# A change to a kernel

A Trainium2 kernel in raw Bass. Each change is traced through the code before it is run; then its result is given, and at the end why.

## The inputs

From the reference program:

~~~python
D_MODEL = 1024
BATCH = 1
SEQ = 512
DEPTH = 1
GRID_W = 64
PLE_DIM = 256
ATT_HEADS = 8
ATT_KV_HEADS = 2
HEAD_DIM = 128
Q_BLOCK = 128
ROPE_THETA = 10000.0
DN_HEADS = 8
DN_DK = 128
DN_DV = 128
CONV_K = 5
CHUNK = 64
EPS = 1e-6
ATT_W = ATT_HEADS * HEAD_DIM
KV_W = ATT_KV_HEADS * HEAD_DIM
DN_KW = DN_HEADS * DN_DK
DN_VW = DN_HEADS * DN_DV
IN_SIZES = (ATT_W, KV_W, KV_W, ATT_W,
            DN_KW, DN_KW, DN_VW, 2 * DN_HEADS, 2 * DN_HEADS, DN_VW,
            D_MODEL, D_MODEL)
IN_W = ATT_W + 2 * KV_W + ATT_W + 2 * DN_KW + DN_VW + 4 * DN_HEADS + DN_VW + 2 * D_MODEL
DEPTH_2 = 2
N_MIXERS = 2
SB_HEADS = 16
SB_HEAD_DIM = D_MODEL // SB_HEADS
DIFF_HEADS = 8
DIFF_HEAD_DIM = D_MODEL // (2 * DIFF_HEADS)
DIFF_V_DIM = 2 * DIFF_HEAD_DIM
ROPE_THETA_2 = 500000.0
ROT_DIM = DIFF_HEAD_DIM // 4
D_FF = -(-8 * D_MODEL // (3 * 256)) * 256
NEG_INF = -1e30
N_SB = (DEPTH_2 + 1) // 2
N_DIFF = DEPTH_2 // 2
_drawn_inputs = setup_inputs
def setup_inputs(seed=0):
    out = dict(first_inputs(seed))
    for name, value in second_inputs(seed + 1).items():
        if name != "x":
            out[name + "_2"] = value
    return out
def setup_inputs(seed=0):
    import zlib
    import numpy as np
    out = dict(_drawn_inputs(seed))
    spreads = {}
    factors = {'q_norm': 8.0,
     'k_norm': 8.0,
     'dn_norm': 3.491,
     'norm_post': 3.733,
     'ple_norm': 4.334,
     'attn_norm_2': 4.256,
     'q_norm_2': 8.0,
     'k_norm_2': 8.0,
     'lambda_q1_2': 4.366,
     'lambda_k1_2': 3.401,
     'lambda_q2_2': 3.251,
     'lambda_k2_2': 8.0,
     'sub_norm_2': 146.119,
     'ffn_norm_2': 4.393}
    for name, (base, spread) in spreads.items():
        noise = np.random.default_rng([zlib.crc32(name.encode()), seed]).standard_normal(out[name].shape)
        drawn = base * np.exp(spread * noise) if base else spread * noise
        out[name] = __import__('jax').numpy.asarray(drawn.astype(out[name].dtype))
    for name, factor in factors.items():
        out[name] = (out[name] * factor).astype(out[name].dtype)
    return out
~~~

## The kernel

This version passes the check below. Parts that the changes do not touch are left out, as marked.

~~~python
import math
from contextlib import ExitStack
import numpy as np
import concourse.bass as bass
from concourse import mybir
F32 = mybir.dt.float32
F32R = mybir.dt.float32r
I32 = mybir.dt.int32
ALU = mybir.AluOpType
ACT = mybir.ActivationFunctionType
AX_X = mybir.AxisListType.X
S = 512
KT = 8
EPS = 1e-6
FFN_TILES = 22
FFN_HALF = 11
LAM_INIT = 0.8 - 0.6 * math.exp(-0.3)
MAGIC = 12582912.0
TWO_PI = 2.0 * math.pi
PI_A = 6.28125
PI_B = 2029.0 / 2 ** 20
PI_C = TWO_PI - PI_A - PI_B
SET_LN_EXP = 6
CONST_NAMES = ["ident", "ones", "blk64", "rot_a", "rot_b", "tri_u", "tri_l", "neg_tri_l", "neg_ones",
               "strict_u", "neg_ge", "neg64"] + [f"lf{s}" for s in range(7)] + [f"lb{s}" for s in range(7)]
VECS = {}
_at = 0
for _n, _w in (("norm_pre", 8), ("norm_post", 8), ("ple_norm", 8), ("attn0", 8), ("attn1", 8), ("ffn0", 8),
               ("ffn1", 8), ("q_norm", 1), ("k_norm", 1), ("dn_norm", 1), ("sub_norm", 1), ("q2", 1), ("k2", 1),
               ("conv", 120), ("a_log", 16), ("dt_bias", 16), ("lq1", 64), ("lk1", 64), ("lq2", 64), ("lk2", 64),
               ("invf", 1)):
    VECS[_n] = (_at, _w)
    _at += _w
NVEC = _at
class Queue:
    def __init__(self, sem):
        self.sem, self.n, self.items, self.waited = sem, 0, [], {}
    def wait(self, *toks):
        for t in toks:
            if t is None:
                continue
            if isinstance(t, (list, tuple)) and not isinstance(t, Tok):
                self.wait(*t)
                continue
            if self.waited.get(id(t.sem), 0) < t.value:
                self.waited[id(t.sem)] = t.value
                self.items.append(("wait", t.sem, t.value))
    def do(self, fn, *after):
        self.wait(*after)
        self.n += 1
        self.items.append(("inc", fn, self.sem, 1))
        return Tok(self.sem, self.n)
    def raw(self, fn, *after):
        self.wait(*after)
        self.items.append(("raw", fn))
    def dma(self, fn, line, *after):
        self.wait(*after)
        line.n += 16
        self.items.append(("inc", fn, line.sem, 16))
        return Tok(line.sem, line.n)
    def emit(self, eng):
        for it in self.items:
            if it[0] == "wait":
                eng.wait_ge(it[1], it[2])
            elif it[0] == "inc":
                it[1](eng).then_inc(it[2], it[3])
            else:
                it[1](eng)
class Tok:
    def __init__(self, sem, value):
        self.sem, self.value = sem, value
class Line:
    def __init__(self, sem):
        self.sem, self.n = sem, 0
class Slot:
    def __init__(self, ap):
        self.ap, self.free = ap, ()
class Ring:
    def __init__(self, aps):
        self.slots, self.i = [Slot(a) for a in aps], -1
    def ready(self):
        return any(s.free is not None for s in self.slots)
    def next(self):
        for _ in self.slots:
            self.i += 1
            s = self.slots[self.i % len(self.slots)]
            if s.free is not None:
                break
        assert s.free is not None, "taken before it was given back"
        free, s.free = s.free, None
        return s, free
def build(nc, wstream, wba, consts, vecs, cossin, pos, xT, pT, outT):
    ctx = ExitStack()
    with ctx:
        def sb(name, shape, dt=F32):
            return ctx.enter_context(nc.sbuf_tensor(name, shape, dt))
        def sem(name):
            return ctx.enter_context(nc.semaphore(name))
        PE, DV, AC, PO, SP = (Queue(sem(n)) for n in ("pe", "dve", "act", "pool", "sp"))
        NRAW, NSPL = 2, 2
        raw = sb("raw", [128, NRAW, 2048])
        spl = sb("spl", [128, NSPL, 2, 2048], F32R)
        x = sb("x", [128, KT, S])
        hh = sb("hh", [128, KT, S], F32R)
        hl = sb("hl", [128, KT, S], F32R)
        cst = sb("cst", [128, len(CONST_NAMES), 128])
        vec = sb("vec", [128, NVEC])
        pad = sb("pad", [128, 2, 520])
        small = sb("small", [128, 640])
        gT = sb("gT", [16, S])
        NA = 40
        with nc.sbuf_tensor("arena", [128, NA, S], F32) as arena:
            pass
        arena_r = sb("arena_r", [128, NA, S], F32R)
        psum = [ctx.enter_context(nc.psum_tensor(f"ps{i}", [128, S], F32)) for i in range(8)]
        def A(i, n=None):
            return arena[:, i, :] if n is None else arena[:, i:i + n, :]
        def R(i):
            return arena_r[:, i, :]
        C = {n: cst[:, i, :] for i, n in enumerate(CONST_NAMES)}
        def V(name, j=0, n=1):
            a = VECS[name][0] + j
            return vec[:, a:a + n]
# ... lines 124 to 126 left out
        def cols(n):
            a = sm_at[0]
            sm_at[0] += n
            assert sm_at[0] <= 640
            return small[:, a:a + n]
        def tt(q, out, a, b, op, *after):
            return q.do(lambda e: e.tensor_tensor(out, a, b, op), *after)
        def ts(q, out, a, s1, s2, op0, op1, *after):
            if s2 is None:
                return q.do(lambda e: e.tensor_scalar(out, a, s1, None, op0), *after)
            return q.do(lambda e: e.tensor_scalar(out, a, s1, s2, op0, op1), *after)
        def stt(out, a, s1, b, op0, op1, *after):
            return DV.do(lambda e: e.scalar_tensor_tensor(out=out, in0=a, scalar=s1, in1=b, op0=op0, op1=op1),
                         *after)
        def act(out, a, func, *after, **kw):
            return AC.do(lambda e: e.activation(out, a, func, **kw), *after)
        def copy(q, out, a, *after):
            if q is AC:
                return AC.do(lambda e: e.activation(out, a, ACT.Copy), *after)
            return q.do(lambda e: e.tensor_copy(out, a), *after)
        def mm(out, lhsT, rhs, start, stop, *after, inc=True):
            f = lambda e: e.matmul(out, lhsT, rhs, start=start, stop=stop, skip_group_check=True)
            return PE.do(f, *after) if inc else PE.raw(f, *after)
        def tr(out, in_, *after, inc=True):
            f = lambda e: e.transpose(out, in_, C["ident"])
            return PE.do(f, *after) if inc else PE.raw(f, *after)
        def split(hi, lo, src, *after):
            t = DV.do(lambda e: e.tensor_copy(hi, src), *after)
            return tt(DV, lo, src, hi.bitcast(F32), ALU.subtract, t)
        l_c = Line(sem("l_c"))
        t_c = [SP.dma(lambda e: e.dma_start(cst[:, :, :], consts), l_c),
               SP.dma(lambda e: e.dma_start(vec[:, :], vecs), l_c)]
# ... lines 159 to 161 left out
        wbr = arena_r[:, 38:40, :].rearrange("p a b -> p (a b)")
        wb_raw, wb_hi, wb_lo = wb[:, 0:256], wbr[:, 256:512], wbr[:, 512:768]
        t_wb = SP.dma(lambda e: e.dma_start(wb_raw, wba), l_x)
        t_cs = SP.dma(lambda e: e.dma_start(A(12, 2), cossin), l_x)
        t_const = t_c[-1]
        t_load = t_cs
        t_pad = DV.do(lambda e: e.memset(pad[:, :, :], 0.0))
        t_eps = DV.do(lambda e: e.memset(eps, EPS))
        AC.raw(lambda e: e.add_instruction(mybir.InstLoadActFuncSet(
            name=nc.get_next_instruction_name(), act_func_set_id=SET_LN_EXP)))
        n_pairs = wstream.shape[0]
        lines = [Line(sem(f"l_w{i}")) for i in range(NRAW)]
        dma_tok, split_tok = {}, {}
        raw_free = [()] * NRAW
        spl_free = [()] * NSPL
        def load_pair(p):
            i = p % NRAW
            dma_tok[p] = SP.dma(lambda e: e.dma_start(raw[:, i, :], wstream[p]), lines[i], raw_free[i])
        def split_pair(p):
            if p >= n_pairs:
                return
            i, j = p % NRAW, p % NSPL
            DV.wait(dma_tok[p], spl_free[j])
            last = None
            for a in range(2):
                c = slice(a * 1024, a * 1024 + 1024)
                last = split(spl[:, j, 0, c], spl[:, j, 1, c], raw[:, i, c])
            split_tok[p] = raw_free[i] = last
            if p + NRAW < n_pairs:
                load_pair(p + NRAW)
# ... lines 192 to 195 left out
        def block():
            p, b = divmod(Stream.blk, 16)
            if b == 5:
                split_pair(p + 1)
            Stream.blk += 1
            j = p % NSPL
            c = slice(b * 128, b * 128 + 128)
            return spl[:, j, 0, c], spl[:, j, 1, c], split_tok[p], b == 15, j
        lanes = {}
        def spawn(lane, gen):
            lanes.setdefault(lane, []).append(gen)
        def step():
            for lane in list(lanes):
                q = lanes[lane]
                if q:
                    try:
                        next(q[0])
                    except StopIteration:
                        q.pop(0)
        def drain(*names):
            n = 0
            while any(lanes.get(k) for k in (names or list(lanes))):
                step()
                n += 1
                assert n < 100000
        class Act_:
            def __init__(self, hi, lo):
                self.hi, self.lo, self.tok = hi, lo, [None] * len(hi)
            def put(self, k, src, *after):
                self.tok[k] = split(self.hi[k], self.lo[k], src, *after)
                return self.tok[k]
        main = Ring([psum[0][:, :], psum[1][:, :]])
        def gemm(a, K, done, ks=None):
            slot, free = main.next()
            PE.wait(free)
            tok = None
            for k in range(K):
                wh, wl, ready, last, j = block()
                f = k == 0
                e = k == K - 1
                mm(slot.ap, wh, a.hi[k], f, False, ready, a.tok[k], inc=False)
                mm(slot.ap, wh, a.lo[k], False, False, inc=False)
                tok = mm(slot.ap, wl, a.hi[k], False, e, inc=last or e)
                if last:
                    spl_free[j] = tok
                if k % 2 == 1 and not e:
                    step()
            done(slot, tok)
            step()
        def gemm_tok(a, done):
# ... lines 246 to 251 left out
            for tb in range(4):
                if tb == 1:
                    split_pair(p + 1)
                slot, free = main.next()
                PE.wait(free)
                c = slice(tb * 128, tb * 128 + 128)
                o = slot.ap[:, 0:256]
# ... lines 259 to 267 left out
        def rstd_from(ps, out, n, *after):
            t = act(out, ps, ACT.Ln, *after, scale=1.0 / n, bias=eps)
            return act(out, out, ACT.Exp, t, scale=-0.5), t
        def sigmoid_(buf, src, *after):
            t = act(buf, src, ACT.Exp, *after, scale=-1.0)
            t = act(buf, buf, ACT.Ln, t, bias=1.0)
            return act(buf, buf, ACT.Exp, t, scale=-1.0)
        class SumSq:
            def __init__(self, acc, tmp):
                self.acc, self.tmp, self.n, self.t_add, self.t_free = acc, tmp, 0, None, [(), ()]
            def add(self, src, *after):
                if self.n == 0:
                    t = act(self.acc, src, ACT.Square, *after)
                    self.t_add = t
                else:
                    i = self.n % 2
                    t = act(self.tmp[i], src, ACT.Square, *after, self.t_free[i])
                    self.t_add = tt(PO, self.acc, self.acc, self.tmp[i], ALU.add, t, self.t_add)
                    self.t_free[i] = self.t_add
                self.n += 1
                return t
            def rstd(self, bank, free, out, n, *after):
                t = mm(bank, C["ones"], self.acc, True, True, self.t_add, free)
                return rstd_from(bank, out, n, t, *after)
# ... lines 292 to 311 left out
        X = [x[:, k, :] for k in range(KT)]
# ... lines 313 to 324 left out
        def rope_gen(key, slot, tok, dst, wcol, ones_m, n, rot_m, cosv, sinv, tmp_ring, aux_ring, after=()):
# ... lines 326 to 344 left out
        def proj_rope(key, dst, wcol):
            def done(slot, tok):
                spawn("rope", rope_gen(key, slot, tok, dst, wcol, C["ones"], 128, C["rot_a"], cosA, sinA,
                                       rope_tmp, aux, (t_load, t_qw)))
            return done
        v_tok = {}
        def v_done(tb, slot, tok):
            t = copy(AC if tb % 2 else DV, vtok[:, tb, :], slot.ap[:, 0:256], tok)
            slot.free = (t,)
            v_tok[tb] = t
        gemm(h, KT, proj_rope("k0", kT[0], V("k_norm")))
        gemm(h, KT, proj_rope("k1", kT[1], V("k_norm")))
        gemm_tok(h, v_done)
        def g3(c):
            return c.rearrange("p (t n) -> p t n", t=4)
        gcol, beta, neg_eg, edec, graw = (cols(64) for _ in range(5))
        gt0, gt1 = cols(64), cols(64)
        eglast = cols(64)
# ... lines 363 to 375 left out
        t1 = act(g3(beta), db, ACT.Exp, tok, scale=-1.0)
        t1 = ts(DV, beta, beta, 1.0, None, ALU.add, None, t1)
# ... lines 378 to 381 left out
        t2 = act(gt1, gt0, ACT.Abs, tl)
        t2 = act(gt1, gt1, ACT.Exp, t2, scale=-1.0)
        t2 = act(gt1, gt1, ACT.Ln, t2, bias=1.0)
        t3 = stt(gt0, gt0, 0.0, gt1, ALU.max, ALU.add, t2)
        alog = cols(16)
        t4 = act(alog, V("a_log", 0, 16), ACT.Exp, t_const)
# ... lines 388 to 395 left out
        t6 = mm(bankc.ap[:, 128:192], C["ones"], graw, False, True)
        t_gcol = copy(DV, gcol, bankc.ap[:, 0:64], t6)
        t7 = act(neg_eg, bankc.ap[:, 0:64], ACT.Exp, t6, t_gcol)
        t_neg = ts(DV, neg_eg, neg_eg, -1.0, None, ALU.mult, None, t7)
        t8 = tt(DV, edec, bankc.ap[:, 128:192], gcol, ALU.subtract, t_gcol, t6, t7)
        t_edec = act(edec, edec, ACT.Exp, t8)
        step()
        bankt = Slot(side[3])
        for tb in range(4):
            t9 = tr(bankt.ap[0:16, tb * 128:tb * 128 + 128], g3(gcol)[:, tb, :], t_gcol, t1, tl, inc=tb == 3)
        t_gT = copy(DV, gT[:, :], bankt.ap[0:16, :], t9)
        gate_tok = (t_gcol, t_beta, t_neg, t_edec, t_gT)
        for i in range(8):
            gemm(h, KT, proj_rope(f"q{i}", qT[i], qw))
        ring_s = Ring([side[3], side[4]])
        ring_t = Ring([side[1], side[2]])
        ring_o = Ring([side[0], side[5]])
        ring_s.slots[0].free = (t_gT,)
        ring_s.slots[1].free = (t7, t8)
        ring_o.slots[0].free = nb.free
        p_ring = Ring([X[0], X[1], X[2]])
# ... lines 417 to 419 left out
        pt_ring.slots[0].free = (t_x_dead,)
# ... lines 421 to 463 left out
        def att_all():
            for hd in range(8):
                yield from gqa_head(hd)
        def silu_done(dst, toks, i):
            def done(slot, tok):
                b, free = sil.next()
                t = sigmoid_(b.ap, slot.ap, tok, free)
                t = tt(DV, dst, slot.ap, b.ap, ALU.mult, t)
                b.free = slot.free = (t,)
                toks[i] = t
            return done
        drain("rope")
        ring_t.slots[0].free = aux.slots[0].free
        ring_t.slots[1].free = aux.slots[1].free
        pt_ring.slots[1].free = rope_tmp.slots[0].free + rope_tmp.slots[1].free
        sil.slots[0].free = rope_tmp.slots[1].free
        sil.slots[1].free = rope_tmp.slots[1].free
# ... lines 481 to 483 left out
        for i in range(8):
            gemm(h, KT, silu_done(ud[i], ud_tok, i))
        drain("att")
        t_att_last = [att_done[i] for i in range(8)]
        dead = (t_att_last, [s.free for s in p_ring.slots], [s.free for s in pt_ring.slots],
                [s.free for s in sil.slots])
        free_tiles = [A(i) for i in range(16)] + [A(i) for i in range(32, 40)] + X
        it = iter(free_tiles)
        keep = Ring([{k: next(it) for k in ("k", "v", "X0", "X1", "AT0", "AT1", "qe0", "qe1", "kd0", "kd1")}
                     for _ in range(2)])
        lev = [{k: next(it) for k in ("B", "C", "M", "T")} for _ in range(2)]
        acc_ring = Ring([next(it), next(it)])
        e_tile, q_tile = next(it), next(it)
        for s in keep.slots + acc_ring.slots:
            s.free = dead
        e_free, q_free, lev_free = [dead], [dead], [dead, dead]
        pads = Ring([pad[:, i, :] for i in range(2)])
        prep_banks = Ring([side[0], side[1], side[2]])
        scan_banks = Ring([side[3], side[4]])
        obank = Slot(side[5])
        for s, t in zip(prep_banks.slots, (ring_o.slots[0].free, ring_t.slots[0].free, ring_t.slots[1].free)):
            s.free = t
        for s, t in zip(scan_banks.slots, (ring_s.slots[0].free, ring_s.slots[1].free)):
            s.free = t
        obank.free = ring_o.slots[1].free
        obank_free = [obank.free]
        conv_in = {}
        prep_done = {}
        dn_tok = {}
        def conv_evict(i):
            def done(slot, tok):
                p, free = pads.next()
                t = copy(AC, p.ap[:, 2:514], slot.ap, tok, free, t_pad)
                slot.free = (t,)
                conv_in[i] = (p, t)
                spawn("conv", conv_gen(i))
            return done
# ... lines 521 to 556 left out
        g4 = lambda ap: ap.rearrange("p (c n) -> p c n", c=4)
        bc4 = lambda m: m.unsqueeze(1).to_broadcast([128, 4, 128])
        def prep_gen(hd):
# ... lines 560 to 563 left out
            K = kp.ap
# ... lines 565 to 587 left out
            yield
            bkk, f = prep_banks.next()
            for c in range(4):
                mm(bkk.ap[:, c * 128:c * 128 + 128], kt_[:, c, :], kt_[:, c, :], c == 0, c == 3, f, inc=False)
            bkq, f = prep_banks.next()
            for c in range(4):
                tkq = mm(bkq.ap[:, c * 128:c * 128 + 128], kt_[:, c, :], qt_[:, c, :], c == 0, c == 3, tq, f,
                         inc=c == 3)
            tX = [None, None]
            for d in range(2):
                L, lf = lev[d], lev_free[d]
                col = d * 8 + hd
                bg_, f = prep_banks.next()
                tg = mm(bg_.ap, C["ident"][0:16, col:col + 1].to_broadcast([16, 128]), gT[:, :], True, True, f,
                        gate_tok)
                t1 = act(L["M"], bg_.ap, ACT.Exp, tg, lf)
                for c in range(4):
                    t2 = ts(DV, g4(L["C"])[:, c, :], g4(bg_.ap)[:, c, :], g3(gcol)[:, c, col:col + 1], 0.0,
                            ALU.subtract, ALU.min, tg, t1, lf)
                bg_.free = (t1, t2)
                edge = 127 if d == 0 else 0
                e0 = (d * 8 + hd) * 4
                t3 = copy(PO, eglast[:, e0:e0 + 4], g4(L["M"])[:, :, edge], t1)
                t4 = tt(PO, K[f"qe{d}"], q_tile, L["M"], ALU.mult, t1, tq, kfree)
                t5 = act(L["C"], L["C"], ACT.Exp, t2)
                t6 = tt(PO, g4(L["C"]), g4(L["C"]), bc4(C["tri_u" if d == 0 else "tri_l"]), ALU.mult, t5)
                t7 = tt(DV, K[f"AT{d}"], bkq.ap, L["C"], ALU.mult, t6, tkq, kfree)
                for c in range(4):
                    t8 = stt(g4(L["B"])[:, c, :], g4(bkk.ap)[:, c, :], g3(beta)[:, c, col:col + 1],
                             g4(L["C"])[:, c, :], ALU.mult, ALU.mult, t6, tkq, lf)
                tX[d] = (t3, t4, t7, t8)
                yield
            q_free[0] = (tX[0], tX[1])
            bkk.free = bkq.free = (tX[0], tX[1])
            Tt, Xt = [None, None], [None, None]
            for s in range(7):
                tM, tC = [None, None], [None, None]
                for d in range(2):
                    L = lev[d]
                    m = C[("lf" if d == 0 else "lb") + str(s)]
                    tC[d] = tt(PO, g4(L["C"]), g4(L["B"]), bc4(m), ALU.mult, tX[d], Tt[d], Xt[d])
                yield
                for d in range(2):
                    L = lev[d]
                    b, f = prep_banks.next()
                    for c in range(4):
                        rhs = C["ident"] if s == 0 else g4(L["T"])[:, c, :]
                        t = mm(b.ap[:, c * 128:c * 128 + 128], g4(L["C"])[:, c, :], rhs, c == 0, c == 3,
                               tC[d], Tt[d], f, inc=c == 3)
                    if s == 0:
                        Tt[d] = tt(DV, g4(L["T"]), bc4(C["ident"]), g4(b.ap), ALU.subtract, t, tX[d])
                        Xt[d] = tt(DV, g4(K[f"X{d}"]), bc4(C["ident"]), g4(L["C"]), ALU.subtract, tC[d], kfree, t)
                        b.free = (Tt[d],)
                    else:
                        tM[d] = copy(AC, L["M"], b.ap, t, Tt[d], Xt[d])
                        b.free = (tM[d],)
                yield
                if s == 0:
                    continue
                for d in range(2):
                    L, XX = lev[d], K[f"X{d}"]
                    if s < 6:
                        b, f = prep_banks.next()
                        for c in range(4):
                            t = mm(b.ap[:, c * 128:c * 128 + 128], g4(XX)[:, c, :], g4(L["M"])[:, c, :], c == 0,
                                   c == 3, tM[d], Xt[d], f, inc=c == 3)
                        Tn = tt(DV, L["T"], L["T"], b.ap, ALU.subtract, t)
                        b.free = (Tn,)
                    b, f = prep_banks.next()
                    for c in range(4):
                        t = mm(b.ap[:, c * 128:c * 128 + 128], g4(L["M"])[:, c, :], g4(XX)[:, c, :], c == 0,
                               c == 3, tM[d], Xt[d], f, inc=c == 3)
                    Xt[d] = tt(DV, XX, XX, b.ap, ALU.subtract, t)
                    b.free = (Xt[d],)
                    if s < 6:
                        Tt[d] = Tn
                    yield
            for d in range(2):
                lev_free[d] = (Xt[d], Tt[d], tX[d])
            prep_done[hd] = (Xt, tX, tv, tkd, tk)
        st = sb("st", [128, 2, 2, 128])
        rv = sb("rv", [128, 2, 2, 128])
        on_t = sb("on_t", [128, 2, S])
        st_tok = [None, None]
        rv_free = [(), ()]
        on_free = [()]
        def scan_gen(hd):
            while hd not in prep_done:
                yield
            kp, _ = keep_of[hd]
            K = kp.ap
# ... lines 679 to 749 left out
        for hd in range(8):
            spawn("prep", prep_gen(hd))
            spawn("scan", scan_gen(hd))
            for j in (1, 0, 2):
                while not pads.ready():
                    step()
                gemm(h, KT, conv_evict(8 * j + hd))
        drain()
        t_all = [list(dn_tok.values()), prep_done[7][0], prep_done[7][1], rv_free, on_free,
                 keep.slots[0].free, keep.slots[1].free]
        T = lambda a, n: [A(a + i) for i in range(n)]
        TR = lambda a, n: [R(a + i) for i in range(n)]
        yA, yD = Act_(TR(16, 8), TR(0, 8)), Act_(TR(24, 8), TR(8, 8))
        halves = Ring([R(38), R(39)])
        def split_in_place(a, src, k, *after):
            b, free = halves.next()
            t = DV.do(lambda e: e.tensor_copy(b.ap, src[k]), free, *after)
            t = tt(DV, a.lo[k], src[k], b.ap.bitcast(F32), ALU.subtract, t)
            a.tok[k] = copy(AC, a.hi[k], b.ap.bitcast(F32), t)
            b.free = (a.tok[k],)
# ... lines 770 to 774 left out
        def gate_done(slot, tok):
            b, free = gates.next()
            gate_of["g"] = (b, sigmoid_(b.ap, slot.ap, tok, free, t_all))
            slot.free = (gate_of["g"][1],)
        mix_a = {}
        def y_att_done(m):
            def done(slot, tok):
                b, t = gate_of["g"]
                mix_a[m] = tt(DV, X[m], slot.ap, b.ap, ALU.mult, tok, t, t_all)
                b.free = slot.free = (mix_a[m],)
            return done
# ... lines 786 to 791 left out
        def y_dn_done(m):
            def done(slot, tok):
                b, t = gate_of["g"]
                p, free = prod.next()
                t = tt(DV, p.ap, slot.ap, b.ap, ALU.mult, tok, t, free, t_all)
                b.free = slot.free = (t,)
                t = tt(DV, X[m], X[m], p.ap, ALU.add, t, mix_a[m])
                p.free = (mix.put(m, X[m], t, t_ya),)
            return done
# ... lines 801 to 807 left out
        ones_bank.free = t_all
# ... lines 809 to 817 left out
        def y_done(m):
            def done(slot, tok):
                y_tok[m] = copy(DV, y[m], slot.ap, tok, t_yd, *sq.t_free)
                sq.add(y[m], y_tok[m])
                slot.free = (y_tok[m],)
            return done
# ... lines 824 to 830 left out
        def e_done(m):
            def done(slot, tok):
                e_tok[m] = copy(AC, e_[m], slot.ap, tok, t_mixread)
                slot.free = (e_tok[m],)
            return done
        for m in range(KT):
            gemm(pa, 2, e_done(m))
        x_tok = [None] * KT
        def add_normed(src, src_tok, s_, gain, each):
            rs = sq_bufs[2]
            t_rs, t_rel = s_.rstd(ones_bank.ap, ones_bank.free, rs, 1024)
            ones_bank.free = (t_rel,)
            for k in range(KT):
                t = stt(src[k], src[k], V(gain, k), rs, ALU.mult, ALU.mult, t_rs, src_tok[k])
                x_tok[k] = tt(DV, x[:, k, :], x[:, k, :], src[k], ALU.add, t, t_x, x_tok[k])
                each(k, x_tok[k])
# ... lines 847 to 850 left out
        gates2.slots[0].free = gates2.slots[1].free = (x_tok[KT - 1],)
        z_tok = {}
        def z_done(m):
            def done(slot, tok):
                b, free = gates2.next()
                t = sigmoid_(b.ap, slot.ap, tok, free)
                z_tok[m] = tt(DV, y[m], b.ap, e_[m], ALU.mult, t, e_tok[m], x_tok[m], *sq2.t_free)
                slot.free = (t,)
                b.free = (z_tok[m],)
                sq2.add(y[m], z_tok[m])
            return done
# ... lines 862 to 864 left out
        def new_squares(after):
            nsq["s"] = SumSq(sq_bufs[0], sq_bufs[1])
            nsq["s"].t_free = [after] * 2
            nsq["first"] = after
        def square_x(k, t):
            nsq["s"].add(x[:, k, :], t, nsq["first"])
        def after_rstd(k, t):
            if k == 0:
                new_squares((t,))
            square_x(k, t)
        add_normed(y, z_tok, sq2, "ple_norm", after_rstd)
        def norm_h(gain, after):
            norm_to(h, gain, None, sq_bufs[1], sq_bufs[2], ones_bank, x_tok, pre=after, squared=nsq["s"])
        norm_h("attn0", z_tok[KT - 1])
        def vproj(a, dst, toks, after):
            for j in range(4):
                def done(tb, slot, tok, j=j):
                    t = copy(AC if tb % 2 else DV, dst[:, tb, j * 256:j * 256 + 256], slot.ap[:, 0:256], tok, after)
                    slot.free = (t,)
                    toks[tb, j] = t
                gemm_tok(a, done)
        def stage_end():
            return (Tok(DV.sem, DV.n), Tok(AC.sem, AC.n), Tok(PO.sem, PO.n), Tok(PE.sem, PE.n))
        v8 = arena[:, 0:8, :].rearrange("p a b -> p (a b)").rearrange("p (t n) -> p t n", t=4)
        o8 = T(8, 8)
        def out_proj(a):
            begin = stage_end()
            new_squares(begin)
            def done(m):
                def f(slot, tok):
                    x_tok[m] = tt(DV, x[:, m, :], x[:, m, :], slot.ap, ALU.add, tok, x_tok[m])
                    slot.free = (x_tok[m],)
                    square_x(m, x_tok[m])
                return f
            for m in range(KT):
                gemm(a, KT, done(m))
        def ffn(i):
# ... lines 902 to 907 left out
            def g_done(slot, tok):
                b, free = sl.next()
                cur["g"] = (b, act(b.ap, slot.ap, ACT.Silu, tok, free, t0))
                slot.free = (cur["g"][1],)
            def u_done(k, after):
                def done(slot, tok):
                    b, t = cur["g"]
                    p, free = pr.next()
                    t = tt(DV, p.ap, slot.ap, b.ap, ALU.mult, tok, t, free, t0)
                    slot.free = b.free = (t,)
                    p.free = (f.put(k, p.ap, t, after, t0),)
                return done
            after = ()
            for half in range(2):
# ... lines 922 to 924 left out
                if half:
                    new_squares(stage_end())
                def d_done(m, half=half):
                    def done(slot, tok):
                        x_tok[m] = tt(DV, x[:, m, :], x[:, m, :], slot.ap, ALU.add, tok, x_tok[m])
                        slot.free = (x_tok[m],)
                        if half and i == 0:
                            square_x(m, x_tok[m])
                        if half and i == 1:
                            SP.dma(lambda e: e.dma_start(outT[:, m, :], x[:, m, :]), l_out, x_tok[m])
                    return done
# ... lines 936 to 940 left out
        def load_ln_exp():
            AC.raw(lambda e: e.add_instruction(mybir.InstLoadActFuncSet(
                name=nc.get_next_instruction_name(), act_func_set_id=SET_LN_EXP)))
# ... lines 944 to 960 left out
        def stick_head(m, b):
            R = sp_lane[b]
# ... lines 963 to 1018 left out
            def q_done(bk, tok):
                tq_["q"] = act(slot_.ap[0], bk.ap, ACT.Copy, tok, free_, scale=0.125)
                bk.free = (tq_["q"],)
            def k_done(bk, tok):
                tq_["k"] = copy(DV, slot_.ap[1], bk.ap, tok, free_)
                bk.free = (tq_["k"],)
# ... lines 1025 to 1031 left out
        halves.slots[0].free = halves.slots[1].free = t0
# ... lines 1033 to 1062 left out
        t1 = DV.do(lambda e: e.tensor_tensor_reduce(kk[:, 64:128], V("lq2", 0, 64), V("lk2", 0, 64), 1.0, 0.0,
                                                    ALU.mult, ALU.add, l2), t_trig)
# ... lines 1065 to 1157 left out
                def done(bk, tok, nm=nm, wc=wc, dst=dst, free_=free_, m=m):
                    spawn("rope", rope_gen((nm, m), bk, tok, dst, wc, C["blk64"], 64, C["rot_b"], cos2, sin2,
                                           rope_tmp, aux, (t_trig, t_q2w, free_)))
# ... lines 1161 to 1166 left out
        halves.slots[0].free = halves.slots[1].free = t0
# ... lines 1168 to 1171 left out
        ffn(1)
        SP.wait(Tok(l_out.sem, l_out.n))
        block_ = ctx.enter_context(nc.Block())
        block_.sync(SP.emit)
# ... lines 1176 to 1179 left out
def shape_constants():
    i = np.arange(128)
    one = lambda m: m.astype(np.float32)
    r, c = i[:, None], i[None, :]
    m = {"ident": one(r == c), "ones": np.ones((128, 128), np.float32), "blk64": one(r // 64 == c // 64),
         "rot_a": one((c == r + 1) & (r % 2 == 0)) - one((r == c + 1) & (c % 2 == 0)),
         "rot_b": one((c == r + 8) & (r % 64 < 8)) - one((r == c + 8) & (c % 64 < 8)),
         "tri_u": one(r <= c), "tri_l": one(r >= c), "neg_tri_l": -one(r >= c),
         "neg_ones": -np.ones((128, 128), np.float32), "strict_u": one(r < c), "neg_ge": -1e30 * one(r >= c),
         "neg64": -1e30 * one((r < 64) & (c < 64))}
    for s in range(7):
        w = 1 << s
        f = one((r // (2 * w) == c // (2 * w)) & (r % (2 * w) < w) & (c % (2 * w) >= w))
        m[f"lf{s}"], m[f"lb{s}"] = f, f.T
    cst = np.stack([m[n].astype(np.float32) for n in CONST_NAMES], axis=1)
    t = np.arange(S)
    inv = (np.float32(10000.0) ** (-np.arange(32, dtype=np.float32) / np.float32(32))).astype(np.float32)
    ang = np.concatenate([(t // 64).astype(np.float32)[:, None] * inv, (t % 64).astype(np.float32)[:, None] * inv], 1)
    cs = np.stack([np.repeat(np.cos(ang), 2, axis=1).T, np.repeat(np.sin(ang), 2, axis=1).T], axis=1)
    inv2 = np.zeros((128, 1), np.float32)
    f2 = (np.float32(500000.0) ** (-np.arange(0, 16, 2, dtype=np.float32) / np.float32(16))).astype(np.float32)
    for b in (0, 8, 64, 72):
        inv2[b:b + 8, 0] = f2
# ... lines 1203 to 1206 left out
    def fm(w, c0, n=1, k0=0, k1=None):
        k1 = w.shape[0] // 128 if k1 is None else k1
        for m in range(n):
            for k in range(k0, k1):
                blocks.append(w[k * 128:k * 128 + 128, c0 + m * 128:c0 + m * 128 + 128])
                if len(blocks) == 16:
                    out.append(np.concatenate(blocks, axis=1))
                    blocks.clear()
    def tm(w, c0, n):
        assert not blocks
        for j in range(n):
            out.append(w[:, c0 + j * 256:c0 + j * 256 + 256].reshape(8, 128, 256).transpose(1, 0, 2).reshape(128, 2048))
# ... lines 1219 to 1224 left out
    for hd in range(8):
# ... lines 1226 to 1243 left out
        for half in range(2):
# ... lines 1245 to 1253 left out
    def put(name, arr):
        s, n = VECS[name]
        v[:, s:s + n] = arr
    col = lambda w: w.reshape(8, 128).T
# ... lines 1258 to 1272 left out
def feature_major(m):
    n = m.shape[1] // 128
    return np.ascontiguousarray(m.T.reshape(n, 128, m.shape[0]).transpose(1, 0, 2))
def kernel(**inputs):
# ... lines 1277 to 1291 left out
    args = [nc.dram_tensor(n, v.shape, mybir.dt.from_np(v.dtype), kind="ExternalInput").ap() for n, v in arrays.items()]
    out = nc.dram_tensor("out_0", (128, KT, S), F32, kind="ExternalOutput").ap()
# ... lines 1294 to 1298 left out
~~~

## The check

Each version is built for the chip and then run in the instruction-level simulator with its race detector on. The run must end, and the outputs must be finite and agree with the reference within bounds. A version can fail by a data race, a semaphore race, a deadlock, NaN or inf, wrong values, a read of memory that it has not written, or a refusal by the build. The simulator fills memory that was never written with NaN and refuses most reads of bytes that still belong to an earlier tile.

## Change 1, to the kernel above

~~~diff
--- before.py
+++ after.py
@@ -22,7 +22,7 @@
 PI_C = TWO_PI - PI_A - PI_B
 SET_LN_EXP = 6
 CONST_NAMES = ["ident", "ones", "blk64", "rot_a", "rot_b", "tri_u", "tri_l", "neg_tri_l", "neg_ones",
-               "strict_u", "neg_ge", "neg64"] + [f"lf{s}" for s in range(7)] + [f"lb{s}" for s in range(7)]
+               "strict_u", "neg_ge", "neg64", "lev01", "lev23", "lev4i"]
 VECS = {}
 _at = 0
 for _n, _w in (("norm_pre", 8), ("norm_post", 8), ("ple_norm", 8), ("attn0", 8), ("attn1", 8), ("ffn0", 8),
@@ -53,6 +53,12 @@
     def raw(self, fn, *after):
         self.wait(*after)
         self.items.append(("raw", fn))
+    def mark_last(self):
+        kind, fn = self.items[-1]
+        assert kind == "raw"
+        self.n += 1
+        self.items[-1] = ("inc", fn, self.sem, 1)
+        return Tok(self.sem, self.n)
     def dma(self, fn, line, *after):
         self.wait(*after)
         line.n += 16
@@ -107,8 +113,10 @@
         vec = sb("vec", [128, NVEC])
         pad = sb("pad", [128, 2, 520])
         small = sb("small", [128, 640])
-        gT = sb("gT", [16, S])
-        NA = 40
+        gTh = sb("gTh", [16, S], F32R)
+        gTl = sb("gTl", [16, S], F32R)
+        ident_r = sb("ident_r", [128, 128], F32R)
+        NA = 41
         with nc.sbuf_tensor("arena", [128, NA, S], F32) as arena:
             pass
         arena_r = sb("arena_r", [128, NA, S], F32R)
@@ -144,7 +152,7 @@
             if q is AC:
                 return AC.do(lambda e: e.activation(out, a, ACT.Copy), *after)
             return q.do(lambda e: e.tensor_copy(out, a), *after)
-        def mm(out, lhsT, rhs, start, stop, *after, inc=True):
+        def mm(out, lhsT, rhs, start, stop, *after, inc=True, tile=False):
             f = lambda e: e.matmul(out, lhsT, rhs, start=start, stop=stop, skip_group_check=True)
             return PE.do(f, *after) if inc else PE.raw(f, *after)
         def tr(out, in_, *after, inc=True):
@@ -165,6 +173,7 @@
         t_cs = SP.dma(lambda e: e.dma_start(A(12, 2), cossin), l_x)
         t_const = t_c[-1]
         t_load = t_cs
+        t_idr = copy(DV, ident_r[:, :], C["ident"], t_const)
         t_pad = DV.do(lambda e: e.memset(pad[:, :, :], 0.0))
         t_eps = DV.do(lambda e: e.memset(eps, EPS))
         AC.raw(lambda e: e.add_instruction(mybir.InstLoadActFuncSet(
@@ -403,7 +412,7 @@
         bankt = Slot(side[3])
         for tb in range(4):
             t9 = tr(bankt.ap[0:16, tb * 128:tb * 128 + 128], g3(gcol)[:, tb, :], t_gcol, t1, tl, inc=tb == 3)
-        t_gT = copy(DV, gT[:, :], bankt.ap[0:16, :], t9)
+        t_gT = split(gTh[:, :], gTl[:, :], bankt.ap[0:16, :], t9)
         gate_tok = (t_gcol, t_beta, t_neg, t_edec, t_gT)
         for i in range(8):
             gemm(h, KT, proj_rope(f"q{i}", qT[i], qw))
@@ -487,16 +496,26 @@
         t_att_last = [att_done[i] for i in range(8)]
         dead = (t_att_last, [s.free for s in p_ring.slots], [s.free for s in pt_ring.slots],
                 [s.free for s in sil.slots])
-        free_tiles = [A(i) for i in range(16)] + [A(i) for i in range(32, 40)] + X
+        free_tiles = [A(i) for i in range(16)] + [A(i) for i in range(32, 41)] + X
         it = iter(free_tiles)
         keep = Ring([{k: next(it) for k in ("k", "v", "X0", "X1", "AT0", "AT1", "qe0", "qe1", "kd0", "kd1")}
                      for _ in range(2)])
-        lev = [{k: next(it) for k in ("B", "C", "M", "T")} for _ in range(2)]
+        LD, LG, LTA = next(it), next(it), next(it)
+        LM = LG
+        LB = [next(it), next(it)]
+        n32 = lambda ap: ap.rearrange("p (g n) -> p g n", n=32)
+        n64 = lambda ap: ap.rearrange("p (g n) -> p g n", n=64)
+        hB, hM, hC0, hC1, hT, hX = (n32(t[:, a:a + 256]) for t in (next(it), next(it), next(it)) for a in (0, 256))
+        TA, M64 = n64(LTA), n64(LM)
+        t_zero = PO.do(lambda e: e.memset(LTA, 0.0), dead)
+        for s in keep.slots:
+            for k in ("X0", "X1"):
+                t_zero = PO.do(lambda e, a=s.ap[k]: e.memset(a, 0.0), dead)
         acc_ring = Ring([next(it), next(it)])
         e_tile, q_tile = next(it), next(it)
         for s in keep.slots + acc_ring.slots:
             s.free = dead
-        e_free, q_free, lev_free = [dead], [dead], [dead, dead]
+        e_free, q_free, lev_free = [dead], [dead], [(dead, t_zero)]
         pads = Ring([pad[:, i, :] for i in range(2)])
         prep_banks = Ring([side[0], side[1], side[2]])
         scan_banks = Ring([side[3], side[4]])
@@ -593,78 +612,149 @@
             for c in range(4):
                 tkq = mm(bkq.ap[:, c * 128:c * 128 + 128], kt_[:, c, :], qt_[:, c, :], c == 0, c == 3, tq, f,
                          inc=c == 3)
+            lf = lev_free[0]
             tX = [None, None]
+            tB = [None, None]
             for d in range(2):
-                L, lf = lev[d], lev_free[d]
                 col = d * 8 + hd
                 bg_, f = prep_banks.next()
-                tg = mm(bg_.ap, C["ident"][0:16, col:col + 1].to_broadcast([16, 128]), gT[:, :], True, True, f,
-                        gate_tok)
-                t1 = act(L["M"], bg_.ap, ACT.Exp, tg, lf)
+                one_col = ident_r[0:16, col:col + 1].to_broadcast([16, 128])
+                mm(bg_.ap, one_col, gTh[:, :], True, False, f, gate_tok, t_idr, inc=False)
+                tg = mm(bg_.ap, one_col, gTl[:, :], False, True)
+                t1 = act(LG, bg_.ap, ACT.Exp, tg, lf, tX[0])
                 for c in range(4):
-                    t2 = ts(DV, g4(L["C"])[:, c, :], g4(bg_.ap)[:, c, :], g3(gcol)[:, c, col:col + 1], 0.0,
-                            ALU.subtract, ALU.min, tg, t1, lf)
+                    t2 = ts(DV, g4(LD)[:, c, :], g4(bg_.ap)[:, c, :], g3(gcol)[:, c, col:col + 1], 0.0,
+                            ALU.subtract, ALU.min, tg, t1, lf, tX[0])
                 bg_.free = (t1, t2)
                 edge = 127 if d == 0 else 0
                 e0 = (d * 8 + hd) * 4
-                t3 = copy(PO, eglast[:, e0:e0 + 4], g4(L["M"])[:, :, edge], t1)
-                t4 = tt(PO, K[f"qe{d}"], q_tile, L["M"], ALU.mult, t1, tq, kfree)
-                t5 = act(L["C"], L["C"], ACT.Exp, t2)
-                t6 = tt(PO, g4(L["C"]), g4(L["C"]), bc4(C["tri_u" if d == 0 else "tri_l"]), ALU.mult, t5)
-                t7 = tt(DV, K[f"AT{d}"], bkq.ap, L["C"], ALU.mult, t6, tkq, kfree)
+                t3 = copy(PO, eglast[:, e0:e0 + 4], g4(LG)[:, :, edge], t1)
+                t4 = tt(PO, K[f"qe{d}"], q_tile, LG, ALU.mult, t1, tq, kfree)
+                t5 = act(LD, LD, ACT.Exp, t2)
+                t6 = tt(PO, g4(LD), g4(LD), bc4(C["tri_u" if d == 0 else "tri_l"]), ALU.mult, t5)
+                t7 = tt(DV, K[f"AT{d}"], bkq.ap, LD, ALU.mult, t6, tkq, kfree)
                 for c in range(4):
-                    t8 = stt(g4(L["B"])[:, c, :], g4(bkk.ap)[:, c, :], g3(beta)[:, c, col:col + 1],
-                             g4(L["C"])[:, c, :], ALU.mult, ALU.mult, t6, tkq, lf)
+                    t8 = stt(g4(LB[d])[:, c, :], g4(bkk.ap)[:, c, :], g3(beta)[:, c, col:col + 1],
+                             g4(LD)[:, c, :], ALU.mult, ALU.mult, t6, tkq, lf)
                 tX[d] = (t3, t4, t7, t8)
+                for b in range(4):
+                    r = slice(32 * b, 32 * b + 32)
+                    tB[d] = copy(DV, hB[r, 4 * d:4 * d + 4, :], g4(LB[d])[r, :, r], t8, lf)
                 yield
             q_free[0] = (tX[0], tX[1])
             bkk.free = bkq.free = (tX[0], tX[1])
-            Tt, Xt = [None, None], [None, None]
-            for s in range(7):
-                tM, tC = [None, None], [None, None]
-                for d in range(2):
-                    L = lev[d]
-                    m = C[("lf" if d == 0 else "lb") + str(s)]
-                    tC[d] = tt(PO, g4(L["C"]), g4(L["B"]), bc4(m), ALU.mult, tX[d], Tt[d], Xt[d])
-                yield
-                for d in range(2):
-                    L = lev[d]
-                    b, f = prep_banks.next()
+            def level_mask(s):
+                src = C[("lev01", "lev23", "lev4i")[s // 2]][:, 64 * (s % 2):64 * (s % 2) + 64]
+                return src.rearrange("p (d n) -> p d n", d=2).unsqueeze(2).to_broadcast([128, 2, 4, 32])
+            d4 = lambda ap: ap.rearrange("p (d c) n -> p d c n", d=2)
+            hC = (hC0, hC1)
+            tCs = [tt(PO, d4(hC[s]), d4(hB), level_mask(s), ALU.mult, tB, lf) for s in range(2)]
+            idc = C["lev4i"][:, 64:96].unsqueeze(1).to_broadcast([128, 8, 32])
+            tXc = tt(DV, hX, idc, hC0, ALU.subtract, tCs[0], lf)
+            tTc = DV.do(lambda e: e.transpose(hT.rearrange("p g n -> p (g n)"), hX.rearrange("p g n -> p (g n)")),
+                        tXc, lf)
+            for s in range(1, 5):
+                yield
+                b, f = prep_banks.next()
+                bb = n32(b.ap[:, 0:256])
+                first = True
+                for g in range(8):
+                    for q in range(4):
+                        r = slice(32 * q, 32 * q + 32)
+                        t = mm(bb[r, g, :], hC[s % 2][r, g, :], hT[r, g, :], True, True, f, tCs[s % 2], tTc,
+                               inc=g == 7 and q == 3)
+                if s < 4:
+                    n = (s + 1) % 2
+                    tCs[n] = tt(PO, d4(hC[n]), d4(hB), level_mask(s + 1), ALU.mult, t if s > 1 else None, tXc)
+                tM = copy(AC, hM, bb, t, lf)
+                b.free = (tM,)
+                yield
+                b, f = prep_banks.next()
+                bb = n32(b.ap[:, 0:256])
+                for g in range(8):
+                    for q in range(4):
+                        r = slice(32 * q, 32 * q + 32)
+                        t = mm(bb[r, g, :], hM[r, g, :], hX[r, g, :], True, True, f, tM, tXc, inc=g == 7 and q == 3)
+                tXc = tt(DV, hX, hX, bb, ALU.subtract, t)
+                b.free = (tXc,)
+                tTc = DV.do(lambda e: e.transpose(hT.rearrange("p g n -> p (g n)"),
+                                                  hX.rearrange("p g n -> p (g n)")), tXc)
+            tE = []
+            for d in range(2):
+                for q in range(4):
+                    r = slice(32 * q, 32 * q + 32)
+                    tE.append(copy(AC, g4(K[f"X{d}"])[r, :, r], hX[r, 4 * d:4 * d + 4, :], tXc, kfree, lf))
+                a = 2 * d
+                for q in range(a, a + 2):
+                    r = slice(32 * q, 32 * q + 32)
+                    tE.append(copy(DV, TA[r, 4 * d:4 * d + 4, 32 * (q - a):32 * (q - a) + 32],
+                                   hT[r, 4 * d:4 * d + 4, :], tTc, lf))
+            yield
+            b, f = prep_banks.next()
+            bb = n32(b.ap[:, 0:256])
+            sd = lambda d, u: (2 * u + d, 2 * u + 1 - d)
+            for d in range(2):
+                for u in range(2):
+                    sr, ds = (slice(32 * q, 32 * q + 32) for q in sd(d, u))
                     for c in range(4):
-                        rhs = C["ident"] if s == 0 else g4(L["T"])[:, c, :]
-                        t = mm(b.ap[:, c * 128:c * 128 + 128], g4(L["C"])[:, c, :], rhs, c == 0, c == 3,
-                               tC[d], Tt[d], f, inc=c == 3)
-                    if s == 0:
-                        Tt[d] = tt(DV, g4(L["T"]), bc4(C["ident"]), g4(b.ap), ALU.subtract, t, tX[d])
-                        Xt[d] = tt(DV, g4(K[f"X{d}"]), bc4(C["ident"]), g4(L["C"]), ALU.subtract, tC[d], kfree, t)
-                        b.free = (Tt[d],)
-                    else:
-                        tM[d] = copy(AC, L["M"], b.ap, t, Tt[d], Xt[d])
-                        b.free = (tM[d],)
-                yield
-                if s == 0:
-                    continue
-                for d in range(2):
-                    L, XX = lev[d], K[f"X{d}"]
-                    if s < 6:
-                        b, f = prep_banks.next()
-                        for c in range(4):
-                            t = mm(b.ap[:, c * 128:c * 128 + 128], g4(XX)[:, c, :], g4(L["M"])[:, c, :], c == 0,
-                                   c == 3, tM[d], Xt[d], f, inc=c == 3)
-                        Tn = tt(DV, L["T"], L["T"], b.ap, ALU.subtract, t)
-                        b.free = (Tn,)
-                    b, f = prep_banks.next()
+                        t = mm(bb[ds, 4 * d + c, :], g4(LB[d])[sr, c, ds], hT[sr, 4 * d + c, :], True, True, f, tTc,
+                               tX[d], inc=c == 3 and u == 1, tile=True)
+                q = AC if d == 0 else DV
+                for u in range(2):
+                    ds = slice(32 * sd(d, u)[1], 32 * sd(d, u)[1] + 32)
+                    tM = copy(q, hM[ds, 4 * d:4 * d + 4, :], bb[ds, 4 * d:4 * d + 4, :], t)
+                if d == 0:
+                    tM0 = tM
+            b.free = (tM0, tM)
+            yield
+            tN = []
+            for d in range(2):
+                b, f = prep_banks.next()
+                bb = n32(b.ap[:, 0:256])
+                for u in range(2):
+                    sr, ds = (slice(32 * q, 32 * q + 32) for q in sd(d, u))
                     for c in range(4):
-                        t = mm(b.ap[:, c * 128:c * 128 + 128], g4(L["M"])[:, c, :], g4(XX)[:, c, :], c == 0,
-                               c == 3, tM[d], Xt[d], f, inc=c == 3)
-                    Xt[d] = tt(DV, XX, XX, b.ap, ALU.subtract, t)
-                    b.free = (Xt[d],)
-                    if s < 6:
-                        Tt[d] = Tn
-                    yield
+                        g = 4 * d + c
+                        mm(bb[sr, g, :], hM[ds, g, :], hX[ds, g, :], True, True, f, tM0, tM, inc=False, tile=True)
+                        if u == d:
+                            mm(bb[ds, g, :], hX[ds, g, :], hM[ds, g, :], True, True, inc=False, tile=True)
+                t = PE.mark_last()
+                for u in range(2):
+                    sr, ds = (slice(32 * q, 32 * q + 32) for q in sd(d, u))
+                    tN.append(ts(DV, g4(K[f"X{d}"])[sr, :, ds], bb[sr, 4 * d:4 * d + 4, :], -1.0, None, ALU.mult,
+                                 None, t, tE))
+                    if u == d:
+                        lc = slice(32 * d, 32 * d + 32)
+                        tN.append(ts(DV, TA[ds, 4 * d:4 * d + 4, lc], bb[ds, 4 * d:4 * d + 4, :], -1.0, None,
+                                     ALU.mult, None, t, tE))
+                b.free = (tN[-1],)
+            yield
+            b, f = prep_banks.next()
+            bb = n64(b.ap)
+            half = (slice(0, 64), slice(64, 128))
             for d in range(2):
-                lev_free[d] = (Xt[d], Tt[d], tX[d])
-            prep_done[hd] = (Xt, tX, tv, tkd, tk)
+                sr, ds = half[d], half[1 - d]
+                for c in range(4):
+                    t = mm(bb[ds, 4 * d + c, :], g4(LB[d])[sr, c, ds], TA[sr, 4 * d + c, :], True, True, f, tN, tE,
+                           inc=c == 3, tile=True)
+                tM = copy(AC if d == 0 else DV, M64[ds, 4 * d:4 * d + 4, :], bb[ds, 4 * d:4 * d + 4, :], t, lf)
+                if d == 0:
+                    tM0 = tM
+            b.free = (tM0, tM)
+            yield
+            b, f = prep_banks.next()
+            bb = n64(b.ap)
+            for d in range(2):
+                sr, ds = half[d], half[1 - d]
+                for c in range(4):
+                    g = 4 * d + c
+                    t = mm(bb[sr, g, :], M64[ds, g, :], g4(K[f"X{d}"])[ds, c, ds], True, True, f, tM0, tM,
+                           inc=c == 3, tile=True)
+                tN.append(ts(DV, g4(K[f"X{d}"])[sr, :, ds], bb[sr, 4 * d:4 * d + 4, :], -1.0, None, ALU.mult, None,
+                             t))
+            b.free = (tN[-1], tN[-2])
+            lev_free[0] = (tN[-1], tN[-2], tX[0], tX[1], tTc)
+            prep_done[hd] = (tN, tX, tv, tkd, tk, tE)
         st = sb("st", [128, 2, 2, 128])
         rv = sb("rv", [128, 2, 2, 128])
         on_t = sb("on_t", [128, 2, S])
@@ -755,7 +845,7 @@
                     step()
                 gemm(h, KT, conv_evict(8 * j + hd))
         drain()
-        t_all = [list(dn_tok.values()), prep_done[7][0], prep_done[7][1], rv_free, on_free,
+        t_all = [list(dn_tok.values()), prep_done[7][0], prep_done[7][1], rv_free, on_free, prep_done[7][5],
                  keep.slots[0].free, keep.slots[1].free]
         T = lambda a, n: [A(a + i) for i in range(n)]
         TR = lambda a, n: [R(a + i) for i in range(n)]
@@ -1187,10 +1277,14 @@
          "tri_u": one(r <= c), "tri_l": one(r >= c), "neg_tri_l": -one(r >= c),
          "neg_ones": -np.ones((128, 128), np.float32), "strict_u": one(r < c), "neg_ge": -1e30 * one(r >= c),
          "neg64": -1e30 * one((r < 64) & (c < 64))}
-    for s in range(7):
+    lev = []
+    for s in range(5):
         w = 1 << s
-        f = one((r // (2 * w) == c // (2 * w)) & (r % (2 * w) < w) & (c % (2 * w) >= w))
-        m[f"lf{s}"], m[f"lb{s}"] = f, f.T
+        f = one((r // (2 * w) == c // (2 * w)) & (r % (2 * w) < w) & (c % (2 * w) >= w))[:32, :32]
+        lev.append(np.tile(np.concatenate([f, f.T], axis=1), (4, 1)))
+    lev.append(np.tile(np.concatenate([np.eye(32), np.zeros((32, 32))], axis=1).astype(np.float32), (4, 1)))
+    for n, j in (("lev01", 0), ("lev23", 2), ("lev4i", 4)):
+        m[n] = np.concatenate([lev[j], lev[j + 1]], axis=1)
     cst = np.stack([m[n].astype(np.float32) for n in CONST_NAMES], axis=1)
     t = np.arange(S)
     inv = (np.float32(10000.0) ** (-np.arange(32, dtype=np.float32) / np.float32(32))).astype(np.float32)
~~~

### Trace

1. The diff in order.
- `CONST_NAMES`: 26 entries become 15; `lf*`/`lb*` give way to `lev01`, `lev23`, `lev4i`.
- `Queue.mark_last`: turns the last raw item into a counted one.
- Buffers: `gT` becomes `gTh`/`gTl`, `ident_r` is added, and `NA` goes from 40 to 41.
- `mm` gains `tile`, which its lambda does not use.
- `t_idr` fills `ident_r`; `t_gT` becomes a split.
- Tiles are dealt anew: `LD`, `LG`, `LTA`, `LB`, six half tiles; `LTA` and the four X tiles are zeroed.
- `prep_gen`: 32-row diagonal levels, then a 32-to-64 merge, then a 64-to-128 merge.
- `prep_done` gains `tE`; `t_all` adds `prep_done[7][5]`.
- `shape_constants` builds 32-wide masks.

2. Space. Per partition, the printed old buffers are raw 16384, spl 32768, x/hh/hl 49152, cst 13312, vec 471*4 = 1884, pad 4160, small 2560, gT 2048, arena 81920, st and rv 4096, on_t 4096: 212380 bytes. The limit is about 208 KiB. The change is cst -5632, gTh/gTl net +2048, ident_r +512, arena +2048: -1024, so 211356. It fits, with any hidden buffers unchanged.

3. Do the tiles suffice? `free_tiles` has 16 + 9 + 8 = 33. Taken: 20 keep, 3, 2, 3, 2, 2 = 32. `LD..LTA` are A36..A38, `LB` is A39 and A40, and the half tiles lie in X0..X2. The iterator is not exhausted.

4. Gate broadcast. `bg_` receives `gTh` with start and `gTl` without, adding to one group. Both operands are F32R: `ident_r` is written by `t_idr`, the gate halves by `split`, and the first matmul waits on `gate_tok, t_idr`. The DVE split has one PSUM source and one SBUF source in its subtract, within the PSUM page's limit of one PSUM input. Whether a zero-step F32R stationary operand is acceptable: the Trainium skill does not say.

5. Shared `LD`/`LG`. For d=0, t1 and t2 wait on `lf`; `tX[0]` is None. For d=1, both wait on `tX[0] = (t3, t4, t7, t8)`, which covers the Pool reads of `LG` and the DVE reads of `LD`. t5 waits on t2, t6 on t5, t7/t8 on t6. No early overwrite.

6. Masks. Each level is [128, 64]: f then f.T, repeated four times. `level_mask(0)` takes `lev01[:, 0:64]`, `level_mask(3)` takes `lev23[:, 64:128]`, `level_mask(4)` takes `lev4i[:, 0:64]`. The view is [128,2,4,32], the shape of `d4(hB)`. `idc` takes the eye in columns 64:96.

7. Can `hC0`/`hC1` be overwritten early? At s=1 PE reads hC1 and Pool refills hC0 after `tXc`, its only reader. At s=2 PE reads hC0; hC1 is refilled after this level's `t`, past s=1's reads. At s=3 hC0 is refilled with mask 4 after `t`; s=4 reads it after `tCs[0]`. At s=4 nothing is refilled. Closed.

8. Level arithmetic. The first matmul gives C^T T = (XC)^T with T = X^T; the second gives M^T X = XCX; DVE subtracts it. The DVE page says its transpose makes independent 32×32 blocks, exactly what hT requires. It waits on `tXc`; the next level's PE waits on `tTc`. The old hT was read by PE before the `t` on which that chain rests.

9. PE tiles and banks. In the levels, row tile q writes quadrant q. In the 32-merge, d=0 uses (sr, ds) = (0,1), (2,3); d=1 uses (1,0), (3,2). Outputs are quadrants 1,3 and 0,2: four distinct quadrants, each from one row tile. In the product stage d=0 writes quadrants 0 and 1 from row tile 1, quadrant 2 from row tile 3; d=1 writes 1 from 0, and 3 and 2 from 2. No quadrant takes two row tiles. The unused `tile` flag looks suspicious, but the TensorE page ties tile position to the operands' start partitions, with 96 allowed.

10. Can ACT read a bank while PE writes it? Yes: in the 32-merge ACT drains quadrants 1 and 3 after d=0's `t` while PE fills 0 and 2. The 64-merge has 2,3 against 0,1, and its last DVE drain of d=0 has 0,1 against 2,3. The PSUM page measures different quadrants of one bank as clean. ACT and DVE drains also use disjoint quadrants. Ring reuse waits on `(tM0, tM)` or the last DVE tokens, so all readers are covered.

11. `mark_last`. For d=0 the last item is u=1, c=3, the first matmul only, raw. For d=1 it is the second matmul, raw. Each is a two-field item; waits precede it. The returned number is one past the previous count, so its readers wait on the final matmul. Every start=True matmul is complete in itself, so the cleared written bits harm no partial sum.

12. Merge arithmetic. hM[ds] = B^T Xs^T; with hX[ds] it gives Xs B Xd at sr, negated into X[sr, ds]. With operands reversed it gives the transpose at ds. TA's column for d=0, u=0 is sr=0, local 0:32, and `lc` is 0:32. For d=1, u=1 sr=3, local 32:64, and `lc` is 32:64. The final stage reads a complete 64-square TA. Correct.

13. Who writes the unfilled blocks of X and TA? The Pool memsets after `dead`. `lev_free` holds the last `t_zero`, whose count covers the five memsets; ACT and DVE wait for it in head 0. Later heads write only the same blocks, so zeros persist as far as the printed lines show. Keep slot 1 is covered by that same wait.

14. M64 aliases LG. Its writers wait on a PE `t`, after PE waited on both `tX`, which contain Pool's t3 and t4. At the next head `lf` holds the last two DVE drains, past PE's M64 reads. The ACT reads of hX are in `tE`, which DVE waits for before `tN`. LB, hB, hM and TA readers all precede these tokens.

15. Consumers. Part of `scan_gen` is left out, so how it takes the six-field `prep_done` and the longer `tN` cannot be judged; no printed line unpacks five fields. `t_all` takes all of `tN`, `tX` and `tE`, which orders the reuse of X and A38/A39. The closures naming hT, hX and LTA see no printed rebinding.

16. Forecast: no printed line yields a fault. The riskiest access is the ACT drain of `bb[ds, ...]` during d=1's matmuls into the same bank, closed by `sd(d, u)`, which sends them to other quadrants. Residual risks are the hidden consumer and operand legality. A pass is expected.

Verdict before the run: it passes the check (chance of passing: 77 in 100).

### Result

The version passed the check.

## Why change 1 passed

A near version failed with a data race:

~~~text
RaceCondition: Serialization hazard (Pool instruction with Q7 core 0 reading SBUF partitions 32-47 then Pool instruction with Q7 core 2 reading SBUF partitions 32-47): the earlier instruction is Pool instruction #32 and engine Pool is only synchronized with Pool instructions through #30 when the current instruction issues; two Q7 cores both reading, or both writing, the same 16 SBUF partitions at the same time can corrupt data and hang the Pool engine (seen on trn2 hardware). Make the Pool engine wait for the earlier instruction's completion before it issues the current one.
Earlier instruction:
[cut]
~~~

From that version to this one:

~~~diff
--- before.py
+++ after.py
@@ -640,5 +640,5 @@
                 for b in range(4):
                     r = slice(32 * b, 32 * b + 32)
-                    tB[d] = copy(PO, hB[r, 4 * d:4 * d + 4, :], g4(LB[d])[r, :, r], t8, lf)
+                    tB[d] = copy(DV, hB[r, 4 * d:4 * d + 4, :], g4(LB[d])[r, :, r], t8, lf)
                 yield
             q_free[0] = (tX[0], tX[1])
@@ -684,9 +684,9 @@
                 for q in range(4):
                     r = slice(32 * q, 32 * q + 32)
-                    tE.append(copy(PO, g4(K[f"X{d}"])[r, :, r], hX[r, 4 * d:4 * d + 4, :], tXc, kfree, lf))
+                    tE.append(copy(AC, g4(K[f"X{d}"])[r, :, r], hX[r, 4 * d:4 * d + 4, :], tXc, kfree, lf))
                 a = 2 * d
                 for q in range(a, a + 2):
                     r = slice(32 * q, 32 * q + 32)
-                    tE.append(copy(PO, TA[r, 4 * d:4 * d + 4, 32 * (q - a):32 * (q - a) + 32],
+                    tE.append(copy(DV, TA[r, 4 * d:4 * d + 4, 32 * (q - a):32 * (q - a) + 32],
                                    hT[r, 4 * d:4 * d + 4, :], tTc, lf))
             yield
@@ -708,7 +708,8 @@
             b.free = (tM0, tM)
             yield
-            b, f = prep_banks.next()
-            bb = n32(b.ap[:, 0:256])
+            tN = []
             for d in range(2):
+                b, f = prep_banks.next()
+                bb = n32(b.ap[:, 0:256])
                 for u in range(2):
                     sr, ds = (slice(32 * q, 32 * q + 32) for q in sd(d, u))
@@ -718,7 +719,5 @@
                         if u == d:
                             mm(bb[ds, g, :], hX[ds, g, :], hM[ds, g, :], True, True, inc=False, tile=True)
-            t = PE.mark_last()
-            tN = []
-            for d in range(2):
+                t = PE.mark_last()
                 for u in range(2):
                     sr, ds = (slice(32 * q, 32 * q + 32) for q in sd(d, u))
@@ -729,5 +728,5 @@
                         tN.append(ts(DV, TA[ds, 4 * d:4 * d + 4, lc], bb[ds, 4 * d:4 * d + 4, :], -1.0, None,
                                      ALU.mult, None, t, tE))
-            b.free = tuple(tN)
+                b.free = (tN[-1],)
             yield
             b, f = prep_banks.next()
~~~

The easiest place to break is the quadrant-sized copying. The four `hB[r, ...]` copies and the `g4(K[f"X{d}"])[r, :, r]` and `TA[r, ...]` copies start at 0, 32, 64 or 96. In this version they are `copy(DV, hB[...` , `copy(AC, g4(K...` and `copy(DV, TA[...`. The printed Pool instructions left in the level code (`t3`, `t4`, `t6`, `tCs`, the memsets) all start at partition 0.

The near version issued the moved copies on `PO`. Cores are counted from the operand's start, so a copy starting at 32 has core 0 reading partitions 32-47, and a full-height instruction has core 2 reading them. That is the message's pair, and its rule decides the case. Likely #30 is `t6`, reached through `t8`, and #32 the `b == 1` copy. The later instruction's identity is cut; `t3` of the next `d` is a candidate, since it waits on `t1` and `tX[0]`, not on `tB`.

A second protection is `b, f = prep_banks.next()` inside the product loop. With one bank for both directions, quadrant 1 took row tiles 1 and 0, and quadrant 2 took 3 and 2. The PSUM page measures that as a collision on trn2; the near version's message does not report it.

The trace in hindsight. The forecast was right. Steps 9 and 10 carried most of it, but no step examined the cores behind Pool operands, the hazard that the near version met.

Step 9 is false as worded: "No quadrant takes two row tiles". Across both directions quadrant 1 takes row tiles 1 and 0, and quadrant 2 takes 3 and 2. It holds only per bank, through the `prep_banks.next()` inside the `d` loop, which the step does not name.

Recounted and sound: 211356 bytes, 33 tiles with 32 taken, five memsets.

The pass settles for the simulator the F32R broadcast operand of step 4 and the left-out consumer of step 15. It leaves the chip open on row tiles 0 to 3 sharing one bank in different quadrants: AWS's wording forbids the bank, the measurement covers one quadrant. Not run.

To carry over. When work is cut into 32-partition pieces, check each piece on Pool against its unsynchronised Pool neighbours with the cores counted from each operand's start, and check per bank and quadrant that no two row tiles of one tiling mode write it unsynchronised.
